# A change to a kernel

A Trainium2 kernel in raw Bass. Each change is traced through the code before it is run; then its result is given, and at the end why.

## The inputs

From the reference program:

~~~python
D_MODEL = 1024
BATCH = 1
SEQ = 256
DEPTH = 1
SSM_WIDTH = D_MODEL // 2
SSM_GROUP = 16
SSM_GROUPS = SSM_WIDTH // SSM_GROUP
SSM_STATE = 64
DT_MIN = 1e-3
DT_MAX = 1e-1
ATTN_HEADS = 8
HEAD_DIM = 64
ATTN_WIDTH = ATTN_HEADS * HEAD_DIM
MOBA_BLOCK = 256
MOBA_TOPK = 3
Q_CHUNK = 64
ROPE_THETA = 500000.0
ROT_DIM = HEAD_DIM // 4
IN_WIDTH = SSM_WIDTH + 3 * ATTN_WIDTH + 2 * D_MODEL
N_EXPERTS = 32
TOP_K = 4
D_FF = D_MODEL
SWIGLU_LIMIT = 7.0
SWIGLU_ALPHA = 1.702
EXPERT_ROWS = 256
RMS_EPS = 1e-5
kernel_name = 'hybrid_s5_moba_moe_block'
_drawn_inputs = setup_inputs
def setup_inputs(seed: int = 0) -> dict:
    key = jax.random.key(seed)
    ks = jax.random.split(key, 32)
    f32 = jnp.float32
    L, D, G, P, C = DEPTH, D_MODEL, SSM_GROUPS, SSM_STATE, SSM_GROUP
    def nrm(k, shape, scale):
        return jax.random.normal(k, shape, f32) * scale
    u01 = jax.random.uniform(ks[8], (L, G), f32)
    return {
        'x': nrm(ks[0], (BATCH, SEQ, D), 1.0),
        'c': nrm(ks[1], (BATCH, D), 1.0),
        'w_ada': nrm(ks[2], (L, D, 6 * D), D ** -0.5),
        'b_ada': nrm(ks[3], (L, 6 * D), 0.01),
        'g_mix': 1.0 + nrm(ks[4], (L, D), 0.01),
        'w_in': nrm(ks[5], (L, D, IN_WIDTH), D ** -0.5),
        'ssm_a_re': -0.5 + nrm(ks[6], (L, G, P), 0.01),
        'ssm_a_im': math.pi * jnp.arange(P, dtype=f32) + nrm(ks[7], (L, G, P), 0.01),
        'ssm_log_dt': math.log(DT_MIN) + u01 * (math.log(DT_MAX) - math.log(DT_MIN)),
        'ssm_b_re': nrm(ks[9], (L, G, P, C), (2 * C) ** -0.5),
        'ssm_b_im': nrm(ks[10], (L, G, P, C), (2 * C) ** -0.5),
        'ssm_c_re': nrm(ks[11], (L, G, C, P), (2 * P) ** -0.5),
        'ssm_c_im': nrm(ks[12], (L, G, C, P), (2 * P) ** -0.5),
        'ssm_d': nrm(ks[13], (L, SSM_WIDTH), 1.0),
        'w_glu': nrm(ks[14], (L, SSM_WIDTH, 2 * D), SSM_WIDTH ** -0.5),
        'w_attn_o': nrm(ks[15], (L, ATTN_WIDTH, D), ATTN_WIDTH ** -0.5),
        'w_out': nrm(ks[16], (L, D, D), D ** -0.5),
        'g_ffn': 1.0 + nrm(ks[17], (L, D), 0.01),
        'w_router': nrm(ks[18], (L, D, N_EXPERTS), D ** -0.5),
        'b_router': nrm(ks[19], (L, N_EXPERTS), 0.01),
        'w_gu': nrm(ks[20], (L, N_EXPERTS, D, 2 * D_FF), D ** -0.5),
        'b_gu': nrm(ks[21], (L, N_EXPERTS, 2 * D_FF), 0.01),
        'w_down': nrm(ks[22], (L, N_EXPERTS, D_FF, D), D_FF ** -0.5),
        'b_down': nrm(ks[23], (L, N_EXPERTS, D), 0.01),
        'g_final': 1.0 + nrm(ks[24], (D,), 0.01),
    }
def setup_inputs(seed=0):
    import zlib
    import numpy as np
    out = dict(_drawn_inputs(seed))
    spreads = {}
    factors = {'g_mix': 6.193,
     'ssm_a_re': 64.0,
     'ssm_log_dt': 20.947,
     'ssm_b_re': 22.472,
     'ssm_b_im': 32.195,
     'ssm_c_re': 25.152,
     'ssm_c_im': 22.018,
     'b_gu': 40.565,
     'b_down': 56.534,
     'g_final': 33.396,
     'ssm_a_im': 5.989,
     'g_ffn': 6.719,
     'b_router': 6.316}
    for name, (base, spread) in spreads.items():
        noise = np.random.default_rng([zlib.crc32(name.encode()), seed]).standard_normal(out[name].shape)
        drawn = base * np.exp(spread * noise) if base else spread * noise
        out[name] = jnp.asarray(drawn.astype(out[name].dtype))
    for name, factor in factors.items():
        out[name] = (out[name] * factor).astype(out[name].dtype)
    return out
~~~

## The kernel

This version passes the check below. Parts that the changes do not touch are left out, as marked.

~~~python
from contextlib import ExitStack
import numpy as np
import concourse.bass as bass
from concourse import mybir
F32 = mybir.dt.float32
I32 = mybir.dt.int32
ALU = mybir.AluOpType
ACT = mybir.ActivationFunctionType
AX = mybir.AxisListType
P = 128
D = 1024
T = 256
TT = T // P
KD = D // P
W = D // 2
# ... lines 16 to 20 left out
CAP = 64
# ... lines 22 to 37 left out
RUN = 4
# ... lines 39 to 68 left out
def build(nc, x, c, w_ada, b_ada, g_mix, w_in, a_re, a_im, log_dt, b_re, b_im, c_re, c_im, ssm_d,
          w_glu, w_attn_o, w_out, g_ffn, w_router, b_router, w_gu, b_gu, w_down, b_down, g_final,
# ... lines 71 to 74 left out
    def sem(name):
        return ctx.enter_context(nc.semaphore(name))
    ring = sb("ring", [P, SLOTS, SLOT])
    x_tok = sb("x_tok", [P, TT, D])
    xn_tok = sb("xn_tok", [P, TT, D])
    hT = sb("hT", [P, KD, T])
    cst = sb("cst", [P, C_ALL])
    ones = sb("ones", [P, P])
# ... lines 83 to 87 left out
    condb = sb("condb", [P, KD, 32])
# ... lines 89 to 91 left out
    at = [0]
# ... lines 93 to 101 left out
    v_tok = cut(TT * W).rearrange("p (i n) -> p i n", i=TT)
# ... lines 103 to 106 left out
    gaT = xn_tok[:, :, :].rearrange("p i d -> p (i d)").rearrange("p (m t) -> p m t", m=KD)
# ... lines 108 to 110 left out
    gate_mix, gate_ffn = gates[:, 0:D], gates[:, D:D + D // 2]
# ... lines 112 to 122 left out
    mx = sb("mx", [P, 2, 8])
    identb, maskb = (condb[:, :, :].rearrange("p k n -> p (k n)").bitcast(BF16)[:, P * j:P * j + P] for j in range(2))
# ... lines 125 to 139 left out
    def stored(k):
        return slice(P * (2 * (k % RUN) + k // RUN), P * (2 * (k % RUN) + k // RUN) + P)
# ... lines 142 to 161 left out
    late = hT.rearrange("p k t -> p (k t)")
    gate, up, sig, act_ = (late[:, 512 * j:512 * j + 512] for j in range(4))
    squares = tmp.rearrange("p r n -> p (r n)")
    actT = tmp[:, 0, :].rearrange("p (j h s) -> p j h s", j=4, h=2)
    ysb = tmp[:, 1, :]
    pick = ptmp[:, 0:TT * CAP // 2].bitcast(BF16).rearrange("p (i s) -> p i s", i=TT)
# ... lines 168 to 174 stand in the diff
    wr = probs[:, 0:256].rearrange("p (k e) -> p k e", k=KD)
    rt = probs[:, 256:640].rearrange("p (j i e) -> p j i e", j=6, i=TT)
    lg = probs[:, 640:704].rearrange("p (i e) -> p i e", i=TT)
    brt = probs[:, 704:736]
    shift_row = lg[0:1, 0, :]
    top = probs[:, 736:752].rearrange("p (i n) -> p i n", i=TT)
# ... lines 181 to 184 left out
    slotI = sb("slotI", [P, COLS])
    itab = sb("itab", [1, 48], I32)
    icnt = sb("icnt", [1, 2], I32)
    ps = ctx.enter_context(nc.psum_tensor("ps", [P, 8, 512], F32))
    gfin = [ps[:, b, :] for b in (2, 4)]
    arrived = [sem(f"arrived{s}") for s in range(SLOTS)]
# ... lines 191 to 197 stand in the diff
        Cblk1_set BT_up CT0_up CT1_up BT_sb CT0_sb CT1_sb phases modrow_sb modT_up mod1_sb sq1 xn1 xT_up
        hD_sb hA_sb proj_sb bu_up scanned xs_set xs_read rot_up rot_read rope_set sc_up negmax expd probs
        probsT_up probsT_sb o_up o_sb mod2_sb row_up row_sb y_skip gelu sig_ga sig_gb sigb_set ya_set
        yb_used merged out_up x1 sq2 xn2 x2T_up h2_sb logit_up top_set ex_set sel_set pos_up pos_sb pos_half rT_up
        rT_sb extra_set cum_up hot_set item_up item_sb hotb_set pick_set hg_up hg_sb gated sig_set
        act_set y_sb pw_up pw_sb pwT_set actT_up actT_sb comb_up comb_add sq3 fin_out
        curve_set angle_set pick_half hg_half up_c gate_s xh_set xr_set xm_set rstd_set
        x_split scale1_set turn turned row_max sqsum2 lnD lnA lnP
        cond_half ada_used Bsum_set mask_set phase_hi scale2_set hgl_up hgl_sb sums_set""".split()
    S = {n: sem(n) for n in names}
# ... lines 208 to 214 left out
    def square(eng, link, n, own):
        a, b = ecos[:, own, n // 2:n // 2 + 1], esin[:, own, n // 2:n // 2 + 1]
        c1, s1 = ecos[:, own, n + 1:n + 2], esin[:, own, n + 1:n + 2]
        link(eng.tensor_tensor(c1, a, a, ALU.mult))
        link(eng.tensor_tensor(s1, b, b, ALU.mult))
        link(eng.tensor_tensor(ecos[:, own, n:n + 1], c1, s1, ALU.subtract))
        link(eng.tensor_tensor(c1, a, b, ALU.mult))
        link(eng.tensor_tensor(esin[:, own, n:n + 1], c1, c1, ALU.add))
    def double(eng, link, n, own, scratch):
        w = min(ST // 2, 512 // n)
        for s in range(own.start, own.stop, w):
# ... lines 226 to 235 left out
    LOW, HIGH = slice(0, ST // 2), slice(ST // 2, ST)
    def first_phase(eng, link, own):
        link(eng.memset(ecos[:, own, 0:1], 1.0))
        link(eng.memset(esin[:, own, 0:1], 0.0))
        link(eng.tensor_copy(ecos[:, own, 1:2], sprm[:, 1, own].unsqueeze(2)))
        link(eng.tensor_copy(esin[:, own, 1:2], sprm[:, 2, own].unsqueeze(2)))
# ... lines 242 to 246 left out
    order = several("first", 0, 1, 2, 3) + several("in", 0, 2) + several("first", 4, 5, 6, 7) + several("in", 1, *range(3, 15))
# ... lines 248 to 251 left out
    use_order = several("first", 0, 1, 2, 3) + several("in", 0) + several("first", 4, 5, 6, 7) + several("in", 2, 1, *range(3, 16))
    use_order += several("ao", 0, 1) + several("glu", 0, 1, 2, 3) + several("out", 0, 1, 2, 3)
    done = {o: n + 1 for n, o in enumerate(use_order)}
    USED = len(use_order)
    def source(kind, n):
        if kind == "first":
            half, sc, k4 = n // 4, n % 4 // 2, n % 2
            return ada[:, 4 * k4:4 * k4 + 4, D * sc + W * half:D * sc + W * half + W]
        if kind == "ada":
            return ada[:, n % KD:n % KD + 1, 2 * D * (1 + n // KD):2 * D * (2 + n // KD)]
        if kind == "in":
            return win[:, 4 * (n % 2):4 * (n % 2) + 4, W * (n // 2):W * (n // 2) + W]
        if kind == "ao":
            return wao[:, :, W * n:W * n + W]
        if kind == "glu":
            j = (0, 2, 1, 3)[n]
            return glu[:, :, W * j:W * j + W]
        return wo[:, 2 * n:2 * n + 2, :]
    PROJ_BANK = (0, 2, 0, 2, 0, 0, 0, 4)
    ROT_BANK = (2, 0)
    MOD_BANK = {1: 6, 2: 2}
    LAST_BANK = (6, 0)
    GU_PIECES, DN_PIECES = 4, 2
# ... lines 275 to 280 stand in the diff
        return ring[:, at_slot(n), :]
    def four(n):
        return ring[:, n:n + 4, :].rearrange("p s n -> p (s n)")
    gu_slots = [mixer_at, four(0), phases_at, four(8)]
    dn_slots = [four(4)[:, 2 * SLOT * j:2 * SLOT * j + 2 * SLOT] for j in range(2)]
    def gu_slot(par, j):
        return gu_slots[2 * par + j // 2].rearrange("p (k n) -> p k n", k=RUN)[:, 2 * (j % 2):2 * (j % 2) + 2, :]
# ... lines 288 to 291 left out
    with nc.Block() as block:
        @block.sync
        def _(sp):
            sp.dma_start(rows[R_C:R_C + KD, :], c.rearrange("a (k p) -> (a k) p", p=P)).then_inc(S["rows_in"], 16)
            sp.dma_start(ident, const[:, C_ID:C_ID + P]).then_inc(S["rows_in"], 16)
            sp.dma_start(x_tok[:, :, :], x[0].rearrange("(i p) d -> p i d", p=P)).then_inc(S["x_in"], 16)
            def wait_free(n):
                if n >= SLOTS:
                    kind, number = order[n - SLOTS]
                    if kind == "ada":
                        sp.wait_ge(S["ada_used"], number + 1)
                    else:
                        sp.wait_ge(w_used, done[kind, number])
            def load_piece(n):
# ... lines 306 to 308 left out
                sp.dma_start(slot(n, src.shape[1]), src).then_inc(arrived[n % SLOTS], 16)
            def gu_rows(e):
                return w_gu[0, bass.ds(e, 1)].rearrange("e (a p b) n -> p (e a) b n", p=P, b=RUN)
            def dn_rows(e):
                return w_down[0, bass.ds(e, 1)].rearrange("e (h p q) n -> p (e h) q n", h=2, p=P)
            def load_gu(e, par, a):
                sp.dma_start(gu_slots[2 * par + a].rearrange("p (k n) -> p k n", k=RUN), gu_rows(e)[:, a]).then_inc(gu_in[GU_PIECES * par + 2 * a], 16)
            def fine_gu(e, par, j):
                b = 2 * (j % 2)
                sp.dma_start(gu_slot(par, j), gu_rows(e)[:, j // 2, b:b + 2]).then_inc(gu_in[GU_PIECES * par + j], 16)
            def load_dn(e, j):
                sp.dma_start(dn_slot(j), dn_rows(e)[:, j]).then_inc(dn_in[j], 16)
            def gu_row(e, par, j, b, s):
                k = 2 * (j % 2) + b
                sp.dma_start(gu_slot(par, j)[:, b:b + 1, :], gu_rows(e)[:, j // 2, k:k + 1]).then_inc(s, 16)
            def dn_two(e, j, b, s):
                sp.dma_start(dn_slot(j)[:, 2 * b:2 * b + 2, :], dn_rows(e)[:, j, 2 * b:2 * b + 2]).then_inc(s, 16)
            def half_gu(e, j, b):
                gu_row(e, e, j, b, gu_in[GU_PIECES * e + j])
            def half_dn(j, b):
                dn_two(0, j, b, dn_in[j])
            for n in range(place["in", 3] + 1):
                load_piece(n)
            sp.dma_start(cst[:, P:], const[:, P:]).then_inc(S["const_in"], 16)
            for r, (b, cc) in enumerate(((b_re, c_re), (b_im, c_im))):
                sp.dma_start(b_in[:, r], b[0].rearrange("(s q) p c -> (q p) s c", q=2)).then_inc(S["const_in"], 16)
                sp.dma_start(c_in[:, r], cc[0].rearrange("(m g) c p -> (g c) m p", m=KW)).then_inc(S["const_in"], 16)
            for n in range(place["in", 3] + 1, place["glu", 0]):
                load_piece(n)
            sp.wait_ge(S["sc_up"], HEADS // 2)
# ... lines 339 to 341 left out
            sp.wait_ge(S["xs_read"], KW)
# ... lines 343 to 345 left out
            sp.wait_ge(w_used, done["ao", 1])
# ... lines 347 to 352 left out
            for j in range(4):
                wait_free(PRE + 4 + j)
                half_dn(j // 2, j % 2)
            sp.wait_ge(S["merged"], 2)
            half_gu(1, 0, 0), half_gu(1, 0, 1), half_gu(1, 1, 1)
            for j in range(4):
# ... lines 359 to 364 stand in the diff
                    load_gu(e, par, a)
            def next_dn(i, e, part=range(DN_PIECES)):
                for j in part:
                    sp.wait_ge(w_used, i * PASS + (USED - PASS + GU_PIECES + j + 1))
                    load_dn(e, j)
            def next_fine_gu(e, par, part=range(GU_PIECES)):
# ... lines 371 to 381 stand in the diff
                next_gu(2 * q + 1, 2 * q + 1, 1)
                next_dn(2 * q, 2 * q)
            with sp.Fori(AHEAD, HALF_AHEAD) as q:
                next_gu(2 * q, 2 * q, 0, (0,))
                next_dn(2 * q - 1, 2 * q - 1)
                next_gu(2 * q, 2 * q, 0, (1,))
                next_gu(2 * q + 1, 2 * q + 1, 1, (0,))
                next_dn(2 * q, 2 * q)
                next_gu(2 * q + 1, 2 * q + 1, 1, (1,))
            with sp.Fori(HALF_AHEAD, COARSE // 2) as q:
                next_dn(2 * q - 1, 2 * q - 1)
                next_gu(2 * q, 2 * q, 0)
                next_dn(2 * q, 2 * q)
                next_gu(2 * q + 1, 2 * q + 1, 1)
            next_dn(COARSE - 1, COARSE - 1)
            next_gu(COARSE, COARSE, 0)
            next_dn(COARSE, COARSE)
            for e in range(COARSE + 1, EXPERTS - 1):
                next_fine_gu(e, e % 2)
                next_dn(e, e)
            z = EXPERTS - 1
            next_fine_gu(z, 1, (0, 1, 2))
            sp.wait_ge(w_used, z * PASS + (USED - 2 * PASS + GU_PIECES))
            gu_row(z, 1, 3, 0, gu_in[GU_PIECES + 3]), gu_row(z, 1, 3, 1, last_gu_in)
            next_dn(z, z, (0,))
            sp.wait_ge(w_used, z * PASS + (USED - PASS + GU_PIECES + DN_PIECES))
            dn_two(z, 1, 0, dn_in[1]), dn_two(z, 1, 1, last_dn_in)
            sp.wait_ge(S["item_sb"], 5)
            count = sp.value_load(icnt[0:1, 0:1], min_val=EXPERTS, max_val=ITEMS)
            with sp.If(count > EXPERTS):
                with sp.Fori(EXPERTS // 2, (ITEMS + 1) // 2) as q:
                    for par in range(2):
                        with sp.If(2 * q + par < count):
                            e = sp.value_load(itab[0:1, bass.ds(2 * q + par, 1)], min_val=0, max_val=EXPERTS - 1)
                            next_gu(2 * q + par, e, par)
                            next_dn(2 * q + par, e)
            for i, h in ((0, 0), (0, 1), (1, 0)):
                own = slice(W * h, W * h + W)
                sp.wait_ge(S["fin_out"], 2 * i + h + 1)
                sp.dma_start(out[0, P * i:P * i + P, own], x_tok[:, i, own]).then_inc(S["out_stored"], 16)
            sp.wait_ge(S["out_stored"], 32 * TT)
        @block.tensor
        def _(pe):
            mm = nc.tensor.matmul
# ... lines 426 to 432 left out
            def first_products(a):
                half, sc, k4 = a // 4, a % 4 // 2, a % 2
                w = slot(take("first", a), 4)
                for kk in range(4):
                    k = 4 * k4 + kk
                    for j in range(4):
                        last = mm(ps[32 * j:32 * j + 32, 5 + half, P * sc:P * sc + P], condb[:, k, :], w[:, kk, P * j:P * j + P],
                                  start=(k == 0), stop=(k == KD - 1), skip_group_check=True)
                last.then_inc(w_used, 1)
# ... lines 442 to 446 left out
            def x_columns(half):
                for k in range(4 * half, 4 * half + 4):
                    for i in range(TT):
                        last = nc.tensor.transpose(xT_bank(k)[:, P * i:P * i + P], xn_tok[:, i, P * k:P * k + P], ident)
# ... lines 451 to 469 left out
            def proj(g, h, part=(0, 1, 2, 3), ms=(0, 1, 2, 3)):
# ... lines 471 to 500 left out
                if part[-1] == 3 and ms[-1] == 3:
                    last.then_inc(w_used, 1)
# ... lines 503 to 552 left out
            def scores(p):
# ... lines 554 to 559 left out
                for c0, t0, s1 in ((0, 0, P), (P, P, T)):
                    for h in range(2):
                        a = HD * h
                        mm(ps[:, HEAD_BANK[h], c0:c0 + s1], qT[a:a + HD, p, t0:t0 + P], kT[a:a + HD, p, 0:s1], start=(c0 == 0), stop=False,
                           skip_group_check=True)
# ... lines 565 to 633 left out
            def gate_row(n):
                pe.wait_ge(S["mod2_sb"], n + 1)
                for k in range(KD):
                    t = (GT1, GT2)[n] + k
                    rows, bank = (slice(0, P), 6 + k // 4) if n == 0 else (slice(CAP * (k // 4), CAP * (k // 4) + CAP), 7)
                    own = ps[rows, bank, :].rearrange("p (n b) -> p b n", b=RUN)[:, k % RUN]
                    last = mm(own, mod[:, t:t + 1].to_broadcast([P, rows.stop - rows.start]), ident, start=True, stop=True, skip_group_check=True)
                last.then_inc(S["row_up"], 1)
            for n in range(2):
# ... lines 643 to 652 left out
                last.then_inc(w_used, 1)
# ... lines 654 to 656 left out
            for n, b in enumerate((4, 6, 0, 2)):
# ... lines 658 to 670 left out
                last.then_inc(w_used, 1)
# ... lines 672 to 676 left out
            def gate_up_biases():
                for h in range(2):
                    for b in range(2):
                        own = slice(EXPERTS * b, EXPERTS * b + EXPERTS)
# ... lines 681 to 700 left out
            def router_shift_rows():
                pe.wait_ge(shift_set, 1)
                mm(ps[:, 3, 2 * EXPERTS:3 * EXPERTS], ones[0:1, :], shift_row, start=True, stop=True,
                   skip_group_check=True).then_inc(S["logit_up"], 1)
# ... lines 705 to 729 left out
            for h in range(2):
                for n in range(4):
                    if (h, n) == (0, 2):
                        pe.wait_ge(S["x1"], 1)
# ... lines 734 to 739 left out
                    if (h, n) == (1, 2):
# ... lines 741 to 743 left out
                        position_sums(ones, 0, 1, True, False).then_inc(S["pos_up"], 1)
                    if (h, n) == (1, 3):
                        pe.wait_ge(S["x1"], 2)
                        router_columns(1, range(4))
                    w = slot(place["out", n], 2)
                    for kk in range(2):
                        k = 2 * n + kk
                        last = mm(ps[:, 6 + h, :], mergedT[:, k, P:T], w[:, kk, 512 * h:512 * h + 512],
                                  start=(k == 0), stop=(k == KD - 1))
                    if h == 1:
                        last.then_inc(w_used, 1)
# ... lines 755 to 757 left out
            pe.wait_ge(S["x_split"], 1)
            for f in range(KD):
                for c in range(3):
                    mm(ps[:, 2 + f // 4, CAP * (f % 4):CAP * (f % 4) + CAP], xpart[:, c, 0, stored(f)], pick[:, 0, :],
                       start=(f % 4 == 0 and c == 0), stop=False, skip_group_check=True)
            pe.wait_ge(S["h2_sb"], 2)
            router(1, range(4))
            pe.wait_ge(S["x1"], 3)
# ... lines 766 to 778 left out
            for f in range(KD):
                last = mm(ps[:, 2 + f // 4, CAP * (f % 4):CAP * (f % 4) + CAP], xn_tok[:, 1, stored(f)], pick32,
                          start=False, stop=True, skip_group_check=True)
                if f % 4 == 3:
                    last.then_inc(S["hgl_up" if f == 3 else "hg_up"], 1)
            def expert_counts():
                for i in range(TT):
                    for a in range(0, P, EXPERTS):
                        last = mm(ps[a:a + EXPERTS, 6, 0:1], sel[:, i, :], ones[:, 0:1],
                                  start=(i == 0), stop=(i == TT - 1), skip_group_check=True)
                last.then_inc(S["pos_up"], 1)
            def gather():
                for f in range(KD):
                    for i in range(TT):
                        for c in range(3):
                            last = mm(ps[:, 2, CAP * f:CAP * f + CAP], xpart[:, c, i, stored(f)], pick[:, i, :],
                                      start=(i == 0 and c == 0), stop=(i == TT - 1 and c == 2), skip_group_check=True)
                last.then_inc(S["hg_up"], 1)
            def further_items():
                own = slice(3 * EXPERTS, P)
                pe.wait_ge(S["pos_sb"], 2)
                for j, src in enumerate((rt[:, 1], rt[:, 2])):
                    for i in range(TT):
                        last = mm(ps[own, 3, T * j + P * i:T * j + P * i + P], src[:, i, :], ident, start=True, stop=True,
                                  skip_group_check=True)
                last.then_inc(S["rT_up"], 1)
                pe.wait_ge(S["extra_set"], 1)
                for a in range(0, P, EXPERTS):
                    mm(ps[a:a + EXPERTS, 6, 1:2], cst[0:EXPERTS, C_TRI32:C_TRI32 + EXPERTS], chunk[0:EXPERTS, 3:4], start=True,
                       stop=True, skip_group_check=True)
                mm(ps[0:1, 6, 2:3], ones[0:EXPERTS, 0:1], chunk[0:EXPERTS, 3:4], start=True, stop=True,
                   skip_group_check=True).then_inc(S["cum_up"], 1)
            def item_table():
                own = slice(3 * EXPERTS, P)
                pe.wait_ge(S["hot_set"], 1)
                for i in range(TT):
                    for a in (0, CAP):
                        t = P * i + a
                        mm(ps[a:a + CAP, 4, 16 * i:16 * i + OVER], rowT[:, 0, t:t + CAP], hot[own, 0, EXPERTS:ITEMS], start=True, stop=False,
                           skip_group_check=True)
                        mm(ps[a:a + CAP, 4, 16 * i:16 * i + OVER], ones[own, 0:CAP], hot[own, 1, EXPERTS:ITEMS], start=False, stop=True,
                           skip_group_check=True)
                mm(ps[:, 4, 2 * CAP:2 * CAP + OVER], ones[own, :], hot[own, 1, EXPERTS:ITEMS], start=True, stop=True, skip_group_check=True)
                mm(ps[0:1, 6, 8:8 + ITEMS], cst[:, C_E:C_E + 1], hot[:, 0, 0:ITEMS], start=True, stop=True,
                   skip_group_check=True).then_inc(S["item_up"], 1)
            def positions(i, first):
                if first:
# ... lines 826 to 828 left out
                for h in range(2):
                    last = mm(ps[CAP * h:CAP * h + CAP, 5, :], hotb[3 * EXPERTS:P, :], brow[3 * EXPERTS:P, 0:2 * T],
                              start=True, stop=True, skip_group_check=True)
                last.then_inc(S["pw_up"], 1)
            def combine(i, t):
                if t == 0:
                    pe.wait_ge(S["y_sb"], i)
                    pe.wait_ge(S["pwT_set"], i)
                for h in range(2):
                    pe.wait_ge(S["comb_add"], i * 4 + max(2 * t + h - 1, 0))
# ... lines 839 to 849 stand in the diff
                    pe.wait_ge(S["hotb_set"], i + 1)
                    gate_up_biases()
                    pe.wait_ge(S["hg_sb"], i + 1)
                for j in range(GU_PIECES):
                    if first and j == 1:
                        expert_counts()
                    if first and j == 2:
                        pe.wait_ge(S["hg_sb"], 1)
                    if first and j == 3:
                        further_items()
                    pe.wait_ge(gu_in[GU_PIECES * par + j], odd if j % 2 else turn * 16 + 16)
                    w = gu_slot(par, j)
                    for kk in range(2):
                        if last_expert and j == GU_PIECES - 1 and kk == 1:
                            pe.wait_ge(last_gu_in, 16)
                        for b in range(2):
                            for h in range(2):
                                last = mm(ps[CAP * h:CAP * h + CAP, b, :], hg[:, 2 * j + kk, :],
                                          w[:, kk, D * b + 512 * h:D * b + 512 * h + 512],
                                          start=False, stop=(j == GU_PIECES - 1 and kk == 1), skip_group_check=True)
                    last.then_inc(w_used, 1)
                    if j == 1 and not first:
                        combine(i, 0)
                if not first:
                    combine(i, 1)
                if last_expert:
                    spread_final()
                else:
                    pe.wait_ge(S["pick_set"], i + 2)
                    if first:
                        pe.wait_ge(S["x_split"], TT)
                    gather()
                if first:
# ... lines 883 to 885 left out
                own = slice(2 * EXPERTS, 3 * EXPERTS)
                for h in range(2):
                    last = mm(ps[CAP * h:CAP * h + CAP, 3, :], hotb[own, :], brow[own, 512 * h:512 * h + 512],
                              start=True, stop=False, skip_group_check=True)
                if first:
                    last.then_inc(S["comb_up"], 2 * TT)
                positions(i, first)
# ... lines 893 to 895 left out
                    last = nc.tensor.transpose(ps[:, j // 2, P * (j % 2):P * (j % 2) + P], act_[:, P * j:P * j + P], ident)
                    if j % 2 == 1:
                        last.then_inc(S["actT_up"], 1)
                for j in range(DN_PIECES):
                    pe.wait_ge(dn_in[j], i * 16 + 32)
                    w = dn_slot(j)
# ... lines 902 to 919 stand in the diff
            pe.wait_ge(S["item_sb"], 5)
            count = pe.value_load(icnt[0:1, 0:1], min_val=EXPERTS, max_val=ITEMS)
            for e in range(COARSE + 1, EXPERTS):
                item(e, e % 2, (e + 1) // 2 + 1 - e % 2, last_expert=(e == EXPERTS - 1), odd=FINE_GU + 16 * ((e - COARSE + 1) // 2))
            with pe.If(count > EXPERTS):
                pe.wait_ge(S["pick_set"], EXPERTS + 1)
                gather()
                with pe.Fori(EXPERTS // 2, (ITEMS + 1) // 2) as q:
                    for par in range(2):
                        with pe.If(2 * q + par < count):
                            item(2 * q + par, par, q + 1)
# ... lines 931 to 935 left out
            for t in range(TT):
                for h in range(2):
                    half = slice(CAP * h, CAP * h + CAP)
                    mm(ps[:, LAST_BANK[t] + h, :], pickwT[half, P * t:P * t + P], ysb[half, :], start=True, stop=True).then_inc(S["comb_up"], 1)
        @block.scalar
        def _(act):
# ... lines 942 to 946 left out
            act.dma_start(rows[R_ADA:R_ADA + 2 * KD, :], ada_bias[0:2 * D].rearrange("(k p) -> k p", p=P)).then_inc(more_rows_in, 16)
            act.dma_start(wide_rows[0:8, :], ada_bias[2 * D:6 * D].rearrange("(k p) -> k p", p=RUN * P)).then_inc(more_rows_in, 16)
# ... lines 949 to 962 left out
            for i in range(TT):
                link(nc.scalar.activation(hT[:, 4 * i:4 * i + 4, :].rearrange("p k t -> p (k t)"), x_tok[:, i, :], ACT.Square,
                                          accum_out=stat[:, 0, i:i + 1]))
            nc.scalar.activation(stat[:, 1, :], stat[:, 0, :], ACT.Sqrt, bias=stat[:, 3, 0:1], scale=1.0 / D).then_inc(S["sq1"], 1)
            def first_row_copy(half):
                act.wait_ge(w_used, done["first", 4 * half + 3])
# ... lines 969 to 981 left out
            def projected(g, dst):
                b = PROJ_BANK[g]
                act.wait_ge(w_used, done["in", 2 * g + 1])
                nc.scalar.copy(dst, ps[:, b:b + 2, :].rearrange("p b (m t) -> p (b m) t", t=dst.shape[2])).then_inc(S["proj_sb"], 1)
            def head_pair(p):
                act.wait_ge(S["negmax"], p + 1)
                for h in range(2):
                    for j, (a, b) in enumerate(((0, P), (P, 3 * P))):
                        c = 2 * j + h
                        nc.scalar.activation(prob[:, h, a:b], ps[:, 2 + h, a:b], ACT.Exp, bias=mx[:, p % 2, c:c + 1],
                                             scale=HD ** -0.5, accum_out=mx[:, p % 2, 4 + c:5 + c]).then_inc(S["expd"], 1)
                act.wait_ge(S["sums_set"], p + 1)
                for h in range(2):
                    for j, (a, b) in enumerate(((0, P), (P, 3 * P))):
                        c = 4 + 2 * j + h
                        nc.scalar.activation(prob[:, h, a:b], prob[:, h, a:b], ACT.Copy, scale=mx[:, p % 2, c:c + 1]).then_inc(S["probs"], 1)
# ... lines 998 to 1031 left out
            for j in range(2):
                act.dma_start(brow[EXPERTS * j:EXPERTS * j + EXPERTS, :], b_gu[0, :, D * j:D * j + D]).then_inc(S["late_in"], 16)
# ... lines 1034 to 1044 left out
            def sigmoid_b(h):
                act.wait_ge(w_used, done["glu", 2 * h + 1])
# ... lines 1047 to 1053 left out
            nc.scalar.copy(gate_mix, ps[:, 6:8, :].rearrange("p b n -> p (b n)")).then_inc(S["row_sb"], 1)
            sigmoid_b(1)
            row_copy(2)
            act.wait_ge(S["x1"], 1)
            nc.scalar.activation(squares, x_tok[:, 0, :], ACT.Square, accum_out=stat[:, 0, 0:1]).then_inc(S["sqsum2"], 1)
            act.wait_ge(S["sqsum2"], 1)
            nc.scalar.activation(stat[:, 1, 0:1], stat[:, 0, 0:1], ACT.Sqrt, bias=stat[:, 3, 0:1], scale=1.0 / D).then_inc(S["sq2"], 1)
# ... lines 1061 to 1063 left out
            nc.scalar.activation(halves(xpart[:, 0, 0]), odd_last(x_tok[:, 0, :]), ACT.Copy, scale=stat[:, 2, 0:1]).then_inc(S["xh_set"], 1)
            act.wait_ge(S["xr_set"], 1)
            nc.scalar.copy(xpart[:, 1, 0], xn_tok[:, 0, :]).then_inc(S["xm_set"], 1)
            act.wait_ge(S["x1"], 2)
            nc.scalar.activation(squares[:, 0:512], x_tok[:, 1, 0:512], ACT.Square, accum_out=mx[:, 0, 0:1]).then_inc(S["sqsum2"], 1)
            act.wait_ge(S["sqsum2"], 2)
            nc.scalar.activation(mx[:, 0, 2:3], mx[:, 0, 0:1], ACT.Identity, bias=stat[:, 3, 0:1], scale=1.0 / D).then_inc(S["sqsum2"], 1)
            act.wait_ge(S["x2T_up"], 2)
            nc.scalar.copy(hT[:, 0:4, P:T], ps[:, 4, :].rearrange("p (k t) -> p k t", k=4)).then_inc(S["h2_sb"], 1)
            act.wait_ge(S["x1"], 3)
            nc.scalar.activation(squares[:, 512:1024], x_tok[:, 1, 512:1024], ACT.Square, accum_out=mx[:, 0, 1:2]).then_inc(S["sqsum2"], 1)
            act.wait_ge(S["x2T_up"], 3)
            nc.scalar.copy(hT[:, 4:6, P:T], ps[:, 1, 0:T].rearrange("p (k t) -> p k t", k=2)).then_inc(S["h2_sb"], 1)
            act.wait_ge(S["sqsum2"], 4)
            nc.scalar.activation(stat[:, 1, 1:2], mx[:, 0, 1:2], ACT.Sqrt, bias=mx[:, 0, 2:3], scale=1.0 / D).then_inc(S["sq2"], 1)
            act.wait_ge(S["rstd_set"], 2)
            nc.scalar.activation(halves(xn_tok[:, 1, :]), odd_last(x_tok[:, 1, :]), ACT.Copy, scale=stat[:, 2, 1:2]).then_inc(S["sq2"], 1)
            act.wait_ge(S["sq2"], 3)
            nc.scalar.copy(xpart[:, 0, 1], xn_tok[:, 1, :]).then_inc(S["xh_set"], 1)
            for i in range(TT):
                act.wait_ge(S["top_set"], i + 1)
                nc.scalar.activation(rt[:, 3, i, :], lg[:, i, :], ACT.Exp, bias=rs[:, i, 0:1]).then_inc(S["ex_set"], 1)
            act.wait_ge(S["xr_set"], 2)
            nc.scalar.copy(xpart[:, 1, 1], xn_tok[:, 1, :]).then_inc(S["xm_set"], 1)
# ... lines 1088 to 1095 stand in the diff
                    act.wait_ge(S["gated"], i * 2 + (g + 1))
                    nc.scalar.activation(sig[:, pair], gate[:, pair], ACT.Sigmoid, scale=ALPHA).then_inc(S["sig_set"], 1)
                for j in range(2):
                    act.wait_ge(S["actT_up"], i * 2 + (j + 1))
                    nc.scalar.copy(actT[:, 2 * j:2 * j + 2].rearrange("p j h s -> p (j h s)"),
                                   ps[:, j, 0:T]).then_inc(S["actT_sb"], 1)
                act.wait_ge(S["pw_up"], i + 1)
                if first:
                    act.wait_ge(S["x_split"], TT)
                else:
                    act.wait_ge(S["pwT_set"], i)
                nc.scalar.copy(poswt, ps[:, 5, :]).then_inc(S["pw_sb"], 1)
            item(0, first=True)
            act.wait_ge(S["row_up"], 4)
            nc.scalar.copy(gate_ffn, ps[:, 7, :]).then_inc(S["row_sb"], 1)
            with act.Fori(1, EXPERTS) as i:
                item(i)
            act.wait_ge(S["item_sb"], 5)
            count = act.value_load(icnt[0:1, 0:1], min_val=EXPERTS, max_val=ITEMS)
            with act.If(count > EXPERTS):
                with act.Fori(EXPERTS, ITEMS) as i:
                    with act.If(i < count):
                        item(i)
            nc.scalar.activation(stat[:, 1, :], stat[:, 3, :], ACT.Sqrt).then_inc(S["sq3"], 1)
# ... lines 1120 to 1127 stand in the diff
            act.wait_ge(last_out, 1)
            act.dma_start(out[0, P:T, W:D], x_tok[:, 1, W:D]).then_inc(S["out_stored"], 16)
        @block.gpsimd
        def _(pool):
            nc.gpsimd.memset(ones[:, :], 1.0).then_inc(S["ones_set"], 1)
            link = linker(pool, S["lnP"])
# ... lines 1134 to 1145 left out
            pool.wait_ge(w_used, done["first", 7])
# ... lines 1147 to 1165 left out
        def _(dve):
# ... lines 1167 to 1176 left out
            V.tensor_copy(condb[:, :, :], cond[:, :].unsqueeze(2).to_broadcast([P, KD, 32])).then_inc(S["cond_set"], 1)
# ... lines 1178 to 1188 left out
            def row(j):
# ... lines 1190 to 1192 left out
            V.tensor_tensor(two(row(5)), two(are[:, :]), dtb, ALU.mult).then_inc(S["angle_set"], 1)
            link(V.tensor_tensor(two(row(6)), two(aim[:, :]), dtb, ALU.mult))
            link(V.tensor_scalar(row(8), row(6), 1.0 / TWO_PI, ROUND, ALU.mult, ALU.add))
            link(V.tensor_scalar(row(8), row(8), -ROUND, None, ALU.add))
# ... lines 1197 to 1200 left out
            for part in parts + [rest]:
                link(V.scalar_tensor_tensor(row(6), row(8), -float(part), row(6), ALU.mult, ALU.add))
            V.tensor_scalar(row(6), row(6), float(np.float32(3.1415925)), -float(np.float32(3.1415925)), ALU.min, ALU.max).then_inc(S["angle_set"], 1)
            dve.wait_ge(S["curve_set"], 4)
            link(V.tensor_tensor(row(1), row(7), row(7), ALU.mult))
            link(V.tensor_scalar(row(1), row(1), -2.0, 1.0, ALU.mult, ALU.add))
            link(V.tensor_tensor(row(8), row(0), row(1), ALU.mult))
            link(V.tensor_tensor(row(9), row(0), row(2), ALU.mult))
            link(V.tensor_scalar(row(8), row(8), -1.0, None, ALU.add))
            link(V.tensor_tensor(row(10), are[:, :], are[:, :], ALU.mult))
            link(V.tensor_tensor(row(11), aim[:, :], aim[:, :], ALU.mult))
            link(V.tensor_tensor(row(10), row(10), row(11), ALU.add))
            link(V.reciprocal(row(10), row(10)))
            dve.wait_ge(S["sq1"], 1)
            link(V.reciprocal(stat[:, 2, :], stat[:, 1, :]))
            for i in range(TT):
                V.tensor_scalar(xn_tok[:, i, :], x_tok[:, i, :], stat[:, 2, i:i + 1], None, ALU.mult).then_inc(S["xn1"], 1)
            link(V.tensor_tensor(row(11), row(8), are[:, :], ALU.mult))
            link(V.tensor_tensor(row(12), row(9), aim[:, :], ALU.mult))
            link(V.tensor_tensor(row(11), row(11), row(12), ALU.add))
            link(V.tensor_tensor(row(3), row(11), row(10), ALU.mult))
            dve.wait_ge(more_cols_up, 1)
            V.tensor_copy(cols[:, KD:R_ALL], ps[:, 0, KD:R_ALL]).then_inc(S["cols_sb"], 1)
            link(V.tensor_tensor(row(11), row(9), are[:, :], ALU.mult))
            link(V.tensor_tensor(row(12), row(8), aim[:, :], ALU.mult))
            link(V.tensor_tensor(row(11), row(11), row(12), ALU.subtract))
            V.tensor_tensor(row(4), row(11), row(10), ALU.mult).then_inc(S["ssm_rows"], 1)
# ... lines 1228 to 1265 left out
            def rotary(n):
# ... lines 1267 to 1269 left out
                for b in range(2):
                    t = tmp[:, b, :].rearrange("p (m t) -> p m t", m=2)
                    own = dst[:, 2 * b:2 * b + 2, :]
# ... lines 1273 to 1284 left out
            def recurrence(j):
# ... lines 1286 to 1297 left out
                V.tensor_tensor(t0, br, cs, ALU.mult).then_inc(S["turn"], 1)
                V.tensor_tensor(t1, bi, cs, ALU.mult).then_inc(S["turn"], 1)
                dve.wait_ge(S["turn"], 4 * j + 2)
                V.tensor_tensor(br, br, sn, ALU.mult).then_inc(S["turn"], 1)
                V.tensor_tensor(bi, bi, sn, ALU.mult).then_inc(S["turn"], 1)
                dve.wait_ge(S["turn"], 4 * j + 4)
# ... lines 1304 to 1312 left out
            def largest(p):
                b = p % 2
                dve.wait_ge(S["sc_up"], p + 1)
                V.tensor_reduce(mx[:, b, 0:2], ps[:, 2:4, 0:P], AX.X, ALU.max).then_inc(S["row_max"], 1)
                V.tensor_reduce(mx[:, b, 2:4], ps[:, 2:4, P:3 * P], AX.X, ALU.max).then_inc(S["row_max"], 1)
                dve.wait_ge(S["row_max"], 2 * p + 2)
                V.tensor_scalar(mx[:, b, 0:4], mx[:, b, 0:4], -HD ** -0.5, None, ALU.mult).then_inc(S["negmax"], 1)
            def inverse_sums(p):
                b = p % 2
                dve.wait_ge(S["expd"], 4 * p + 4)
                V.reciprocal(mx[:, b, 4:8], mx[:, b, 4:8]).then_inc(S["sums_set"], 1)
# ... lines 1324 to 1335 left out
            def ada_part(a):
# ... lines 1337 to 1341 left out
                elif a == KD:
                    dve.wait_ge(w_used, done["in", 15])
# ... lines 1344 to 1362 left out
            def attended(h):
                dve.wait_ge(S["sig_gb"], 1)
                dve.wait_ge(w_used, done["ao", h])
# ... lines 1366 to 1399 left out
            def add_rows_of(i, n, width, banks):
# ... lines 1401 to 1403 left out
                V.tensor_tensor(x_tok[:, i, part], x_tok[:, i, part], scr, ALU.add).then_inc(S["x1"], 1)
# ... lines 1405 to 1428 left out
            def expert_of(i):
                V.tensor_copy(hotb, hot[:, 0, bass.ds(i, 1)].to_broadcast([P, CAP])).then_inc(S["hotb_set"], 1)
# ... lines 1431 to 1449 left out
            V.tensor_tensor(xpart[:, 2, 0], xn_tok[:, 0, :], xpart[:, 1, 0], ALU.subtract).then_inc(S["x_split"], 1)
            dve.wait_ge(w_used, USED)
# ... lines 1452 to 1461 left out
            def first_modulated(half):
                f4 = slice(4 * half, 4 * half + 4)
                dve.wait_ge(S["hg_up" if half else "hgl_up"], 1)
                V.tensor_tensor(hg[:, f4, :], ps[:, 2 + half, 0:T].rearrange("p (f s) -> p f s", f=4),
                                scale2[:, f4].unsqueeze(2).to_broadcast([P, 4, CAP]), ALU.mult).then_inc(S["hg_half" if half else "turn"], 1)
                if half:
                    dve.wait_ge(S["hg_half"], 1)
                else:
                    dve.wait_ge(S["turn"], 4 * 2 * KW + 1)
# ... lines 1471 to 1475 left out
            V.tensor_tensor(xn_tok[:, 1, :], xn_tok[:, 1, :], xpart[:, 0, 1], ALU.subtract).then_inc(S["xr_set"], 1)
# ... lines 1477 to 1490 left out
            V.tensor_tensor(xpart[:, 2, 1], xn_tok[:, 1, :], xpart[:, 1, 1], ALU.subtract).then_inc(S["x_split"], 1)
            def modulated(done):
                dve.wait_ge(S["hg_up"], done)
                V.tensor_tensor(hg, ps[:, 2, :].rearrange("p (f s) -> p f s", f=KD),
                                scale2[:, :].unsqueeze(2).to_broadcast([P, KD, CAP]), ALU.mult).then_inc(S["hg_half"], 1)
                dve.wait_ge(S["hg_half"], done)
                V.tensor_tensor(hg, hg, mod[:, SH2:SH2 + KD].unsqueeze(2).to_broadcast([P, KD, CAP]), ALU.add).then_inc(S["hg_sb"], 1)
# ... lines 1498 to 1501 left out
            V.tensor_scalar(chunk[:, 3:4], chunk[:, 0:1], float(3 * CAP), chunk[:, 2:3], ALU.is_gt, ALU.add).then_inc(S["extra_set"], 1)
# ... lines 1503 to 1512 left out
            V.scalar_tensor_tensor(base, base, -float(CAP), oh, ALU.mult, ALU.mult).then_inc(S["hot_set"], 1)
# ... lines 1514 to 1517 left out
            def scaled_rows(i):
                dve.wait_ge(w_used, i * PASS + USED)
# ... lines 1520 to 1525 left out
            def item(i, first=False, last_expert=False):
                dve.wait_ge(S["hg_up"], i + 1)
                choose(i + 1)
                if not first:
                    weights_of(i - 1, i)
                    scaled_rows(i)
                    dve.wait_ge(S["comb_add"], i * 4)
                    add_rows(i, 0)
                dve.wait_ge(w_used, i * PASS + (USED + GU_PIECES))
                pair = [slice(2 * P * g, 2 * P * g + 2 * P) for g in range(2)]
                for g in range(2):
                    V.tensor_scalar(rows_of(gate[:, pair[g]]), down_pair(ps[:, 0, :], g), LIMIT, None, ALU.min).then_inc(S["gated"], 1)
                for g in range(2):
                    V.tensor_scalar(rows_of(up[:, pair[g]]), down_pair(ps[:, 1, :], g), LIMIT, -LIMIT, ALU.min, ALU.max).then_inc(S["up_c"], 1)
                    dve.wait_ge(S["sig_set"], i * 2 + (g + 1))
                    V.tensor_tensor(gate[:, pair[g]], gate[:, pair[g]], sig[:, pair[g]], ALU.mult).then_inc(S["gate_s"], 1)
                    dve.wait_ge(S["gate_s"], i * 2 + (g + 1))
                    dve.wait_ge(S["up_c"], i * 2 + (g + 1))
                    V.scalar_tensor_tensor(act_[:, pair[g]], up[:, pair[g]], 1.0, gate[:, pair[g]], ALU.add, ALU.mult).then_inc(S["act_set"], 1)
                if first:
                    dve.engine_nop().then_inc(S["comb_add"], 2 * TT)
                else:
                    add_rows(i, 1)
                if not last_expert:
                    modulated(i + 2)
                dve.wait_ge(S["actT_up"], i * 2 + 2)
                expert_of(i + 1)
# ... lines 1553 to 1556 left out
            V.tensor_scalar(slotI[:, EXPERTS:ITEMS], ps[:, 4, 2 * CAP:2 * CAP + OVER], -1.0, cst[:, C_SL:C_SL + 1], ALU.mult, ALU.add).then_inc(S["item_sb"], 1)
# ... lines 1558 to 1575 left out
            V.tensor_tensor(ysb, x_tok[:, 1, W:D], gfin[1], ALU.mult).then_inc(last_scaled, 1)
            dve.wait_ge(S["sq3"], 2)
            link(V.reciprocal(stat[:, 2, 0:1], stat[:, 1, 0:1]))
            for h in range(2):
                own = slice(W * h, W * h + W)
                V.scalar_tensor_tensor(x_tok[:, 0, own], x_tok[:, 0, own], stat[:, 2, 0:1], gfin[h], ALU.mult, ALU.mult).then_inc(S["fin_out"], 1)
# ... lines 1582 to 1584 left out
            V.scalar_tensor_tensor(x_tok[:, 1, 0:W], x_tok[:, 1, 0:W], stat[:, 2, 1:2], gfin[0], ALU.mult, ALU.mult).then_inc(S["fin_out"], 1)
# ... lines 1586 to 1600 left out
~~~

## The check

Each version is built for the chip and then run in the instruction-level simulator with its race detector on. The run must end, and the outputs must be finite and agree with the reference within bounds. A version can fail by a data race, a semaphore race, a deadlock, NaN or inf, wrong values, a read of memory that it has not written, or a refusal by the build. The simulator fills memory that was never written with NaN and refuses most reads of bytes that still belong to an earlier tile. The race detector takes semaphore waits and drains, with what follows from them, as order. Queue order serves between TensorE's matmuls and transposes, except in the row-tile case below; on another engine it does not order a compute instruction's write after an earlier compute instruction's read, whatever the distance. It also counts as data races, when nothing orders them, two engines on one PSUM bank and 32-partition quadrant, reads included; two matmuls from different row tiles of one tiling mode into one bank and quadrant; and two Pool instructions in which different Q7 cores both read or both write the same 16 partitions, the cores being counted from each operand's start partition. A wait on an engine's compute instruction covers its earlier compute instructions. Most reads of SBUF or PSUM bytes last written under another tensor's name are refused, padding included.

## Change 1, to the kernel above

~~~diff
--- before.py
+++ after.py
@@ -168,7 +168,8 @@
     hotb = ptmp[:, CAP:2 * CAP]
     pick32 = ptmp[:, 2 * CAP:3 * CAP]
     wr2 = ptmp[:, 256:512].rearrange("p (k e) -> p k e", k=KD)
-    gfin_row = [xn_tok[32 * h:32 * h + 1, 0, 0:W] for h in range(2)]
+    gfin_row = [xn_tok[32 * r:32 * r + 1, 1, 3 * T:4 * T] for r in range(4)]
+    early_rows = [gate_mix, xn_tok[:, 0, :]]
     poswt, pickwT = xn_tok[:, 1, 0:2 * T], xn_tok[:, 1, 2 * T:3 * T]
     brow = cst[:, C_COS:C_COS + D]
     rowT = brow[3 * EXPERTS:P, 0:2 * T].rearrange("p (j t) -> p j t", j=2)
@@ -191,7 +192,7 @@
     gu_in = [sem(f"gu_in{s}") for s in range(2 * 4)]
     dn_in = [sem(f"dn_in{s}") for s in range(2)]
     w_used = sem("w_used")
-    last_gu_in, last_dn_in, x_sums = sem("last_gu_in"), sem("last_dn_in"), sem("x_sums")
+    last_gu_in, last_dn_in, early_dn_in = sem("last_gu_in"), sem("last_dn_in"), sem("early_dn_in")
     last_scaled, last_out = sem("last_scaled"), sem("last_out")
     more_rows_in, more_cols_up, shift_set = sem("more_rows_in"), sem("more_cols_up"), sem("shift_set")
     names = """x_in const_in rows_in ssm_in late_in gfin_in out_stored ones_set cols_up cols_sb cond_set ssm_rows sprm_up sprm_sb Bblk_set Cblk0_set
@@ -275,6 +276,7 @@
     PASS = GU_PIECES + DN_PIECES
     FINE, AHEAD, HALF_AHEAD, COARSE = 5, 6, 10, 28
     FINE_GU = 16 * 4
+    EARLY = 4
     def at_slot(n):
         return (n - PRE) % SLOTS
     def held(n):
@@ -359,6 +361,10 @@
                 wait_free(PRE + 8 + j)
                 half_gu(1, 2 + j // 2, j % 2)
             half_gu(1, 1, 0)
+            sp.wait_ge(S["x1"], 3)
+            sp.wait_ge(S["x_split"], 1)
+            for b in range(2):
+                sp.dma_start(early_rows[b], dn_rows(EARLY)[:, 1, 2 + b]).then_inc(early_dn_in, 16)
             def next_gu(i, e, par, part=(0, 1)):
                 for a in part:
                     sp.wait_ge(w_used, i * PASS + (USED - 2 * PASS + 2 * a + 2))
@@ -371,11 +377,14 @@
                 for j in part:
                     sp.wait_ge(w_used, e * PASS + (USED - 2 * PASS + j + 1))
                     fine_gu(e, par, j)
-            with sp.Fori(1, FINE // 2 + 1) as q:
-                next_fine_gu(2 * q, 0)
-                next_dn(2 * q - 1, 2 * q - 1)
-                next_fine_gu(2 * q + 1, 1)
-                next_dn(2 * q, 2 * q)
+            for e in range(1, FINE):
+                next_fine_gu(e + 1, (e + 1) % 2)
+                if e == EARLY:
+                    next_dn(e, e, (0,))
+                    sp.wait_ge(w_used, e * PASS + (USED - PASS + GU_PIECES + DN_PIECES))
+                    dn_two(e, 1, 0, dn_in[1])
+                else:
+                    next_dn(e, e)
             with sp.Fori(FINE // 2 + 1, AHEAD) as q:
                 next_gu(2 * q, 2 * q, 0)
                 next_dn(2 * q - 1, 2 * q - 1)
@@ -839,11 +848,11 @@
                     half = slice(CAP * h, CAP * h + CAP)
                     mm(ps[:, 6 + h, :], pickwT[half, P * t:P * t + P], ysb[half, :], start=True, stop=True).then_inc(S["comb_up"], 1)
             def spread_final():
-                pe.wait_ge(S["gfin_in"], 32)
-                for h in range(2):
-                    own = slice(32 * h, 32 * h + 1)
-                    mm(gfin[h], ones[own, :], gfin_row[h], start=True, stop=True)
-            def item(i, par, turn, first=False, last_expert=False, odd=FINE_GU):
+                pe.wait_ge(S["gfin_in"], 64)
+                for r in range(4):
+                    own = slice(32 * r, 32 * r + 1)
+                    mm(gfin[r // 2][:, T * (r % 2):T * (r % 2) + T], ones[own, :], gfin_row[r], start=True, stop=True, skip_group_check=True)
+            def item(i, par, turn, first=False, last_expert=False, odd=FINE_GU, early=False):
                 if first:
                     pe.wait_ge(S["hgl_sb"], 1)
                 else:
@@ -902,18 +911,21 @@
                     for q in range(4):
                         if last_expert and j == DN_PIECES - 1 and q == 2:
                             pe.wait_ge(last_dn_in, 16)
+                        if early and j == DN_PIECES - 1 and q == 2:
+                            pe.wait_ge(early_dn_in, 32)
+                        row = early_rows[q - 2] if early and j == DN_PIECES - 1 and q >= 2 else w[:, q]
                         if j == 0 and q % 2 == 0:
                             pe.wait_ge(S["actT_sb"], i * 2 + (q // 2 + 1))
                         for h in range(2):
-                            last = mm(ps[CAP * h:CAP * h + CAP, 3, :], actT[:, q, j, :], w[:, q, 512 * h:512 * h + 512],
+                            last = mm(ps[CAP * h:CAP * h + CAP, 3, :], actT[:, q, j, :], row[:, 512 * h:512 * h + 512],
                                       start=False, stop=(j == DN_PIECES - 1 and q == 3), skip_group_check=True)
                     last.then_inc(w_used, 1)
             item(0, 0, 1, first=True, odd=32)
             gate_row(1)
             item_table()
-            with pe.Fori(0, FINE // 2) as q:
+            for q in range(FINE // 2):
                 item(2 * q + 1, 1, q + 1, odd=q * 16 + 32)
-                item(2 * q + 2, 0, q + 2, odd=q * 16 + 48)
+                item(2 * q + 2, 0, q + 2, odd=q * 16 + 48, early=(2 * q + 2 == EARLY))
             with pe.Fori(FINE // 2, COARSE // 2) as q:
                 item(2 * q + 1, 1, q + 1)
                 item(2 * q + 2, 0, q + 2)
@@ -1088,8 +1100,8 @@
             act.wait_ge(S["rT_up"], 1)
             nc.scalar.copy(brow[3 * EXPERTS:P, 0:2 * T], ps[3 * EXPERTS:P, 3, :]).then_inc(S["rT_sb"], 1)
             act.wait_ge(S["x_split"], TT)
-            for h in range(2):
-                act.dma_start(gfin_row[h], g_final[W * h:W * h + W].rearrange("(a d) -> a d", a=1)).then_inc(S["gfin_in"], 16)
+            for r in range(4):
+                act.dma_start(gfin_row[r], g_final[T * r:T * r + T].rearrange("(a d) -> a d", a=1)).then_inc(S["gfin_in"], 16)
             def item(i, first=False):
                 for g in range(2):
                     pair = slice(2 * P * g, 2 * P * g + 2 * P)
@@ -1120,8 +1132,8 @@
             act.wait_ge(S["sq3"], 1)
             for i in range(TT):
                 act.wait_ge(S["comb_add"], count * 4 + (2 * i + 2))
-                nc.scalar.activation(late[:, D * i:D * i + D], x_tok[:, i, :], ACT.Square, accum_out=mx[:, i, 0:1]).then_inc(x_sums, 1)
-                act.wait_ge(x_sums, i + 1)
+                nc.scalar.activation(late[:, D * i:D * i + D], x_tok[:, i, :], ACT.Square, accum_out=mx[:, i, 0:1]).then_inc(S["sqsum2"], 1)
+                act.wait_ge(S["sqsum2"], 4 + i + 1)
                 nc.scalar.activation(stat[:, 1, i:i + 1], mx[:, i, 0:1], ACT.Sqrt, bias=stat[:, 3, 0:1], scale=1.0 / D).then_inc(S["sq3"], 1)
             act.wait_ge(last_scaled, 2)
             nc.scalar.activation(x_tok[:, 1, W:D], ysb, ACT.Copy, scale=stat[:, 2, 1:2]).then_inc(last_out, 1)
~~~

### Trace

1. The hunks, in order.
- H1: `gfin_row` becomes four rows of T=256 at partitions 0, 32, 64, 96, columns 768:1024 of `xn_tok[:, 1]`. New `early_rows = [gate_mix, xn_tok[:, 0, :]]`.
- H2: semaphore `x_sums` is replaced by `early_dn_in`.
- H3: `EARLY = 4`.
- H4: SP waits `x1 >= 3` and `x_split >= 1`, then issues two DMAs of `dn_rows(4)[:, 1, 2 + b]` into `early_rows[b]`, 16 each on `early_dn_in`.
- H5: the SP `Fori` is unrolled. For e=4 only rows 0:2 of piece 1 go to `dn_slot(1)`.
- H6: `spread_final` waits `gfin_in >= 64` and issues four matmuls into banks 2, 2, 4, 4. `item` gains `early`.
- H7: item 4 reads rows q=2,3 of piece 1 from `early_rows` after `early_dn_in >= 32`. The PE `Fori` is unrolled.
- H8: four `g_final` DMAs on ACT, on `gfin_in`.
- H9: the last squares count on `sqsum2`, with waits 5 and 6.

2. H5, order of the loads. The old loop ran q=1,2: gu2, dn1, gu3, dn2, gu4, dn3, gu5, dn4. The new loop runs e=1..4: gu2 (par 0), dn1, gu3 (par 1), dn2, gu4, dn3, gu5, dn4. The sequence and the parities agree. For e=4 the explicit wait is `4*6 + USED - 6 + 4 + 2 = USED + 24`. `next_dn` with j=1 gives `24 + USED - 6 + 4 + 1 + 1`, the same value. That count means item 3 has finished with both pieces.

3. `dn_in[1]` counts. Item 0 gets two halves, 32 in all. Each later item adds 16, so item i waits `i*16 + 32`. For e=4, `dn_two(e, 1, 0, dn_in[1])` adds 16 and brings the count to 96, which is item 4's wait. The next increment comes only after `w_used` shows item 4 done. Rows 2:4 of `dn_slot(1)` keep expert 3's data and item 4 does not read them, since `row` switches at `q >= 2`.

4. H4, shapes and the wait. `dn_rows(4)` is `p (e h) q n` with h=2, q=4, n=1024, so `[:, 1, 2 + b]` is [128, 1024]. `gate_mix = gates[:, 0:D]` and `xn_tok[:, 0, :]` are both [128, 1024]. `early_dn_in >= 32` is the full count of both DMAs, so no partial sum meets it. Row q=2 maps to `early_rows[0]`, loaded from row 2, and q=3 maps to row 3.

5. Can the new SP waits block? `x1` and `x_split` come from DVE before the expert items. They depend on the mixer weights, which SP has already issued above this point. No cycle forms.

6. Are the old readers of `xn_tok[:, 0, :]` finished before the DMA writes it? ACT's copy into `xpart[:, 1, 0]` reads it and increments `xm_set`. DVE's subtract into `xpart[:, 2, 0]` reads that copy's output and increments `x_split` to 1. The `xm_set` wait would sit in lines left out. `gaT` aliases the same bytes and is consumed before `merged`, which SP already waits for. The old `gfin_row` lived in this region, and H1 moves it away, so no later printed write lands there before item 4.

7. `gate_mix` is written by ACT (`row_sb`). Its reader is in `add_rows_of`, whose lines are left out; that function ends in the `x1` increment. PE's waits show `x1` reaching 3. `gate_ffn = gates[:, D:D + D // 2]` is disjoint from columns 0:1024.

8. H1 and H8, the new `gfin_row` bytes. `poswt` is columns 0:512 and `pickwT` is 512:768, so 768:1024 is free. The ACT DMAs follow `act.wait_ge(S["x_split"], TT)`, raised by the last DVE read of `xn_tok[:, 1, :]`. PE also reads `xn_tok[:, 1, stored(f)]` in the `pick32` matmuls. `stored(f)` starts at 128·(2(f%4) + f//4), so f=3 and f=7 cover 768:896 and 896:1024. Is that read ordered before the DMA? ACT first waits `rT_up >= 1`, which `further_items` increments inside item 0, later on PE than those matmuls. A wait on an engine's compute instruction covers its earlier compute instructions, so this closes. The four DMAs give 64, matching the wait.

9. H6 by hand, with `gfin = [ps[:, 2, :], ps[:, 4, :]]`:
- r=0: operands at partition 0, output bank 2, columns 0:256.
- r=1: operands at partition 32, output bank 2, columns 256:512.
- r=2: operands at partition 64, output bank 4, columns 0:256.
- r=3: operands at partition 96, output bank 4, columns 256:512.
Each has K=1 and `ones[own, :]` gives M=128, so each output covers all four quadrants. The Trainium skill, "TensorE: Matmul & The Clock Gate", states that the row tile position follows the start partition of `lhsT` and `rhs`, at 0, 32, 64 or 96. All four starts are legal. They are four different row tiles of one shape, so of one tiling mode.

10. Is anything placed between r=0 and r=1? The only wait is `pe.wait_ge(S["gfin_in"], 64)`, ahead of the loop. No matmul in the loop carries a `then_inc`, and no drain appears. The old code sent row tile 0 to bank 2 and row tile 32 to bank 4, so no bank was shared. Now row tiles 0 and 32 both write bank 2, and tiles 64 and 96 both write bank 4. The Trainium skill, "PSUM — Partial Sum Buffer", states that different row tiles cannot access one bank at the same time, that software must synchronise them, and that disjoint columns do not avoid a collision. The check does not accept queue order across row tiles of one tiling mode into one bank and quadrant. `skip_group_check=True` adds no ordering. `spread_final` runs for `last_expert`, e=31, on every run. This is a PSUM conflict between r=0 and r=1.

11. Values of H6 apart from the conflict. `start=True` on r=1 clears the written-bits of bank 2 but leaves r=0's data, and nothing in the loop accumulates. Bank 2 would hold `g_final[0:512]` and bank 4 `g_final[512:1024]`, as before.

12. H9. The printed increments of `sqsum2` are four: the tile 0 Square, the first half Square, the Identity, and the second half Square. The wait for 4 confirms that total. The final squares raise it to 5 and 6, each waited for at once on ACT. Each wait can be met by one increment only.

13. H7 unrolling. q=0,1 give items 1, 2, 3, 4 with the same `odd` values as before. `early` is true only for item 4. The semaphore total is unchanged and no tensor is added.

14. Weighing. The counts in H4, H5, H7 and H9 agree, and the new DMA targets are ordered wherever the lines are printed. The reads named in steps 6 and 7 rest partly on unseen lines and show no fault. The pair of matmuls in step 10 is unordered on every schedule. The forecast is a data race, a PSUM bank conflict between row tiles 0 and 32 on bank 2 in `spread_final`.

Verdict before the run: it fails with a data race (chance of passing: 7 in 100).

### Result

The version failed with a data race.

~~~text
PsumBankConflict: PSUM bank conflict (core 0): PE WRITE(ps) and the earlier PE WRITE(ps) both use PSUM bank 2, partitions 0-31, and nothing orders them: the earlier instruction is PE instruction #4354 and engine PE is only synchronized with PE instructions through #4335. PSUM collision: two Tensor Engine matmuls from different row tiles (stationary operands at SBUF partitions 0 and 32, tiling mode 32x128) write the same PSUM bank quadrant (partitions 0-127 and 0-127) without ordering. The PE array runs different row tiles of one tiling mode concurrently; on trn2 this is NRT error 1004 (PSUM_COLLISION) at 4 or more fp32 columns per matmul and silently wrong sums at 1-2 columns.
Prior Instruction I-2997 :  PE Matmult wait:S[gfin_in]>=64 out=[dt.float32@ps_set+1024:[[4096, 128], [1, 256]]] in=[dt.float32@xn_tok_set+1792:[[2048, 1], [1, 256]], dt.float32@ones_set:[[128, 1], [1, 128]]] start_tensor_calc=True stop_tensor_calc=True tile_size=(32, 128) tile_position=(0, 0) 
Current Instruction I-2998 :  PE Matmult out=[dt.float32@ps_set+1280:[[4096, 128], [1, 256]]] in=[dt.float32@xn_tok_set+67328:[[2048, 1], [1, 256]], dt.float32@ones_set+4096:[[128, 1], [1, 128]]] start_tensor_calc=True stop_tensor_calc=True tile_size=(32, 128) tile_position=(32, 0) 
~~~

## Trying a fix

Step 10 found this: instructions I-2997 and I-2998 are r=0 and r=1 of `spread_final`, at tile positions (0, 0) and (32, 0), both in PSUM bank 2. Tiles 64 and 96 repeat it in bank 4. Full-height matmuls that select row 32r remove the row tiles.

~~~diff
--- before.py
+++ after.py
@@ -851,6 +851,6 @@
                 pe.wait_ge(S["gfin_in"], 64)
                 for r in range(4):
-                    own = slice(32 * r, 32 * r + 1)
-                    mm(gfin[r // 2][:, T * (r % 2):T * (r % 2) + T], ones[own, :], gfin_row[r], start=True, stop=True, skip_group_check=True)
+                    pick_row = ident[:, 32 * r:32 * r + 1].to_broadcast([P, P])
+                    mm(gfin[r // 2][:, T * (r % 2):T * (r % 2) + T], pick_row, xn_tok[:, 1, 3 * T:4 * T], start=True, stop=True, skip_group_check=True)
             def item(i, par, turn, first=False, last_expert=False, odd=FINE_GU, early=False):
                 if first:
~~~

All four matmuls now span 128 rows, so queue order serves within each bank. Column 32r of `ident` is one only at partition 32r, so every output row equals that `g_final` quarter. The new risk is the other 124 partitions of columns 768:1024: they should hold finite residuals that DVE wrote before `x_split` reached 2, unless a left-out line writes there later. `ident` stays live for the transposes. That risk is small. Chance of passing: 88 in 100.

The patched version passed the check.

The run confirms that the full-height matmuls remove the conflict and that the values stay within bounds, so the other partitions of the row block were finite; the patched version was not run on a chip. The patch cures the fault and adds no wait. It gives up the one-row contraction: each matmul now reads all 128 partitions of columns 768:1024. No hunk of the change was tested alone.

## Why change 1 failed

The deciding rule is in the check's terms: queue order serves between TensorE's matmuls and transposes, except across row tiles of one tiling mode into one bank and quadrant. The Trainium skill, "PSUM — Partial Sum Buffer", agrees that software must synchronise different row tiles on one bank. Before the change, one matmul per bank in `spread_final` protected these lines. A chip would be harmed too: that page reports error 1004 at four or more fp32 columns per matmul.

The trace in hindsight. Steps 9 and 10 decided it, and both hold. Steps 6 and 7 rested on left-out lines (the `xm_set` wait, the reader of `gate_mix`); step 5 assumed from left-out lines what `x1` and `x_split` depend on, and step 12 counted printed `sqsum2` increments only, while a wait for at least 4 does not confirm a total as that step says. The patched version keeps the early DMAs and those waits unchanged and passes, which settles these doubts for the simulator. The bank 4 pair named in step 10 is also gone from the patched version.

To carry over. When one matmul is split into several small-K matmuls, tabulate each one's operand start partition against its PSUM bank. Two different row tiles of one tiling mode on one bank and quadrant need a semaphore or drain between them, even on disjoint columns.
